# A change to a kernel

A Trainium2 kernel in Tile for eight cores. Each change is traced through the code before it is run; then its result is given, and at the end why.

## The inputs

From the reference program:

~~~python
D_MODEL = 1024
BATCH = 1
SEQ = 512
DEPTH = 1
DEC_BATCH = 1
DEC_SEQ = 1024
PAST_LEN = 128
D_RNN = D_MODEL
N_LRU_HEADS = 8
LRU_BLOCK = D_RNN // N_LRU_HEADS
LRU_C = 8.0
CONV_A_WIDTH = 4
CONV_A_LEFT = 2
D_FNET = D_MODEL // 2
N_FNET_GROUPS = 4
FNET_GROUP = D_FNET // N_FNET_GROUPS
D_FF = 2816
CONV_F_WIDTH = 3
CONV_F_LEFT = 1
N_MOD = 6
RMS_EPS = 1e-6
D_IN = 2 * D_RNN + D_FNET + 2 * D_MODEL
kernel_name = "hybrid_rglru_fnet_convffn_encoder"
_drawn_inputs = setup_float32
def setup_float32(seed: int = 0) -> dict:
    key = jax.random.key(0)
    ks = jax.random.split(key, 32)
    f32 = jnp.float32
    nrm = lambda k, shape, scale: jax.random.normal(k, shape, f32) * scale
    p = jax.random.uniform(ks[13], (DEPTH, 2, D_RNN), f32, 0.9, 0.999)
    return {
        'x_prompt': nrm(ks[0], (BATCH, SEQ, D_MODEL), 1.0),
        'x_sample': nrm(ks[1], (DEC_BATCH, DEC_SEQ, D_MODEL), 1.0),
        'c_prompt': nrm(ks[2], (BATCH, D_MODEL), 1.0),
        'c_sample': nrm(ks[3], (DEC_BATCH, D_MODEL), 1.0),
        'w_ada': nrm(ks[4], (DEPTH, D_MODEL, N_MOD * D_MODEL), D_MODEL ** -0.5),
        'b_ada': nrm(ks[5], (DEPTH, N_MOD * D_MODEL), 0.02),
        'g_pre_mix': 1.0 + nrm(ks[6], (DEPTH, D_MODEL), 0.02),
        'w_in': nrm(ks[7], (DEPTH, D_MODEL, D_IN), D_MODEL ** -0.5),
        'conv_w': nrm(ks[8], (DEPTH, CONV_A_WIDTH, D_RNN), CONV_A_WIDTH ** -0.5),
        'conv_b': nrm(ks[9], (DEPTH, D_RNN), 0.02),
        'w_lru_a': nrm(ks[10], (DEPTH, 2, N_LRU_HEADS, LRU_BLOCK, LRU_BLOCK), LRU_BLOCK ** -0.5),
        'b_lru_a': nrm(ks[11], (DEPTH, 2, D_RNN), 0.02),
        'w_lru_x': nrm(ks[12], (DEPTH, 2, N_LRU_HEADS, LRU_BLOCK, LRU_BLOCK), LRU_BLOCK ** -0.5),
        'b_lru_x': nrm(ks[14], (DEPTH, 2, D_RNN), 0.02),
        'lru_lambda': jnp.log(p) - jnp.log1p(-p),
        'w_a_out': nrm(ks[15], (DEPTH, D_RNN, D_MODEL), D_RNN ** -0.5),
        'w_b_out': nrm(ks[16], (DEPTH, D_FNET, D_MODEL), D_FNET ** -0.5),
        'w_o': nrm(ks[17], (DEPTH, D_MODEL, D_MODEL), D_MODEL ** -0.5),
        'g_post_mix': 1.0 + nrm(ks[18], (DEPTH, D_MODEL), 0.02),
        'g_pre_ffn': 1.0 + nrm(ks[19], (DEPTH, D_MODEL), 0.02),
        'w_up': nrm(ks[20], (DEPTH, D_MODEL, 2 * D_FF), D_MODEL ** -0.5),
        'ffn_conv_w': nrm(ks[21], (DEPTH, CONV_F_WIDTH, 2 * D_FF), CONV_F_WIDTH ** -0.5),
        'ffn_conv_b': nrm(ks[22], (DEPTH, 2 * D_FF), 0.02),
        'w_down': nrm(ks[23], (DEPTH, D_FF, D_MODEL), D_FF ** -0.5),
        'g_post_ffn': 1.0 + nrm(ks[24], (DEPTH, D_MODEL), 0.02),
    }
def setup_float32(seed=0):
    import zlib
    import numpy as np
    out = dict(_drawn_inputs(seed))
    spreads = {}
    factors = {'g_pre_mix': 4.285,
     'conv_b': 2.863,
     'b_lru_a': 8.0,
     'b_lru_x': 8.0,
     'g_post_mix': 5.209,
     'g_pre_ffn': 13.772,
     'ffn_conv_b': 16.051,
     'g_post_ffn': 20.907}
    for name, (base, spread) in spreads.items():
        noise = np.random.default_rng([zlib.crc32(name.encode()), seed]).standard_normal(out[name].shape)
        drawn = base * np.exp(spread * noise) if base else spread * noise
        out[name] = __import__('jax').numpy.asarray(drawn.astype(out[name].dtype))
    for name, factor in factors.items():
        out[name] = (out[name] * factor).astype(out[name].dtype)
    return out
def setup_inputs():
    return {k: jnp.asarray(v).astype(jnp.bfloat16) for k, v in setup_float32(0).items()}
~~~

## The kernel

This version passes the check below. Parts that the changes do not touch are left out, as marked.

~~~python
from contextlib import ExitStack
import ml_dtypes
import numpy as np
# ... lines 4 to 9 stand in the diff
OP = mybir.AluOpType
GROUPS = [list(range(8))]
CORES = ("core_a", "core_b", "hbm")
D = 1024
NS, NP = 1024, 512
WS, WP = NS // 8 + 2, NP // 8 + 2
W = WS + WP
DFF = 2816
NFT = DFF // 128
EPS = 1e-6
# ... lines 20 to 29 left out
def _dft_tables():
    bf = ml_dtypes.bfloat16
    def seq(n, per):
# ... lines 33 to 44 left out
    both = np.concatenate([seq(NS, NS // 8), seq(NP, NP // 8)], 1)
    return both.astype(bf), ch.astype(bf)
# ... lines 47 to 52 left out
    return m.reshape(8 * 128, 4).astype(ml_dtypes.bfloat16)
class InOrder:
    def __init__(self, tc, eng):
        self.tc, self.eng = tc, eng
    def __getattr__(self, name):
        fn = getattr(self.eng, name)
        def call(*args, **kwargs):
            return self.tc.keep_in_program_order(fn(*args, **kwargs))
# ... lines 61 to 68 stand in the diff
    mask_d = nc.inline_tensor(_halo_mask(), name="halo_mask_tbl")
# ... lines 70 to 75 stand in the diff
    with ExitStack() as es:
        const = es.enter_context(tc.sbuf_pool(name="const", bufs=1))
        wts = es.enter_context(tc.sbuf_pool(name="wts", bufs=1))
        mid = es.enter_context(tc.sbuf_pool(name="mid", bufs=1))
        s1es = ExitStack()
        s1 = s1es.enter_context(tc.sbuf_pool(name="s1", bufs=1))
        mm = s1.tile([128, 2, 1536], BF, name="mm")
        gya = s1.tile([128, 1536], BF, name="gya")
        xas = s1.tile([128, NS + 3], BF, name="xas")
        xap = s1.tile([128, NP + 3], BF, name="xap")
# ... lines 86 to 93 stand in the diff
        s0es = ExitStack()
        s0 = s0es.enter_context(tc.sbuf_pool(name="s0", bufs=1))
        crow = const.tile([16, 128], BF, name="crow")
        ACT.dma_start(out=crow[0:8, :], in_=ins["c_sample"][0, :].rearrange("(k p) -> k p", p=128))
        ACT.dma_start(out=crow[8:16, :], in_=ins["c_prompt"][0, :].rearrange("(k p) -> k p", p=128))
        idb = const.tile([128, 128], BF, name="idb")
        ACT.dma_start(out=idb[:], in_=idb_d[:, :])
        lamb = const.tile([128, 2], BF, name="lamb")
        with nc.allow_non_contiguous_dma("two columns"):
            ACT.dma_start(out=lamb[:], in_=ins["lru_lambda"][0, :, :].rearrange("d p -> p d"))
# ... lines 104 to 109 stand in the diff
            in_=wada[0, :, bass.ds(pid * 256, 256)].rearrange("(k p) n -> p k n", p=128),
        )
        xin = []
        for c in range(3):
            t = s0.tile([128, 4, D], BF, name=f"xin{c}")
            xin.append(t)
        def load_x(c, h):
            hs = slice(2 * h, 2 * h + 2)
            SP.dma_start(out=xin[c][:, hs, :],
# ... lines 119 to 121 left out
        v1row = const.tile([56, 128], BF, name="v1row")
        v2row = const.tile([9, 128], BF, name="v2row")
        v3row = const.tile([24, 128], BF, name="v3row")
        POOL.dma_start(out=v1row[0:48, :], in_=ins["b_ada"][0, :].rearrange("(k p) -> k p", p=128))
        POOL.dma_start(out=v1row[48:56, :], in_=ins["g_pre_mix"][0, :].rearrange("(k p) -> k p", p=128))
        idf = const.tile([16, 16], F32, name="idf")
        POOL.dma_start(out=idf[:], in_=idf_d[:, :])
        def win_cols(base, n, at):
            SP.dma_start(
                out=wall[:, :, at : at + n],
                in_=win[0, :, bass.ds(pid * n + base, n)].rearrange("(k p) n -> p k n", p=128),
            )
        load_x(1, 0)
        for t, n in ((xas, NS), (xap, NP)):
            POOL.memset(t[:, 0:2], 0.0)
            POOL.memset(t[:, n + 2 : n + 3], 0.0)
        for gi in range(3):
            for lo, n in ((0, 128), (WS, 64)):
                POOL.memset(send[:, 0:1, gi, lo : lo + 1], 0.0)
# ... lines 141 to 148 stand in the diff
        pt = ps1.enter_context(tc.psum_pool(name="pt", bufs=3))
        pm = ps1.enter_context(tc.psum_pool(name="pm", bufs=4))
        px = ps1.enter_context(tc.psum_pool(name="px", bufs=1))
        POOL.dma_start(out=v2row[0:4, :], in_=ins["conv_w"][0, :, :])
        POOL.dma_start(out=v2row[4:5, :], in_=ins["conv_b"][:, :])
        POOL.dma_start(out=v2row[5:7, :], in_=ins["b_lru_a"][0, :, :])
        POOL.dma_start(out=v2row[7:9, :], in_=ins["b_lru_x"][0, :, :])
        sel = const.tile([2, 2, 128], BF, name="sel")
# ... lines 157 to 162 stand in the diff
        DVE.tensor_scalar(csb[:], csl[:], 0.5, None, OP.mult)
        cps = px.tile([128, 16], BF, name="px")
        PE.transpose(cps[:], csb[:], idb[0:16, 0:16])
# ... lines 166 to 183 stand in the diff
                PE.matmul(mps[:], cTv[:, k, :], wt[:, k, :], start=(k == 0), stop=(k == 7))
            mrow = const.tile([2, n], F32, name=f"mrow{n}")
            DVE.tensor_copy(mrow[:], mps[:])
            for g in gated:
                DVE.tensor_copy(g, mrow[0:1, 0:1])
            with tc.collective(replica_groups=GROUPS, shared_outs=[gathered[:]], sems=1) as cc:
                (recv,) = cc.sems
                inc = cc.remote_dma_broadcast_einops(
                    gathered[:], mrow[:], remote_sem=recv, repeat="R p f -> S (R p) f"
# ... lines 193 to 199 stand in the diff
        DVE.tensor_copy(vT[:], vps[:])
# ... lines 201 to 214 stand in the diff
            in_=wada[0, :, bass.ds(pid * 512 + 2048, 512)].rearrange("(k p) n -> p k n", p=128),
        )
        dft = s1.tile([128, 8 * 2 * WS + 4 * 2 * WP], BF, name="dft")
        SP.dma_start(out=dft[:], in_=dft_d[bass.ds(pid * 128, 128), :])
        dft_s = dft[:, 0 : 8 * 2 * WS].rearrange("p (t n) -> p t n", t=8)
        dft_p = dft[:, 8 * 2 * WS :].rearrange("p (t n) -> p t n", t=4)
        chan = s1.tile([128, 256], BF, name="chan")
        SP.dma_start(out=chan[:], in_=chan_d[:, :])
        xos = s0.tile([128, D], BF, name="xos")
        xop = s0.tile([64, D], BF, name="xop")
        xoh = s0.tile([4, D], BF, name="xoh")
        SP.dma_start(out=xos[:], in_=xs[0, bass.ds(pid * 128, 128), :])
        SP.dma_start(out=xop[:], in_=xp[0, bass.ds(pid * 64, 64), :])
        wA = wts.tile([128, 8, D], BF, name="wA", tag="ta")
        wB = wts.tile([128, 4, D], BF, name="wB", tag="tb")
        wO = wts.tile([128, 8, D], BF, name="wO", tag="to")
        SP.dma_start(out=wA[:], in_=ins["w_a_out"][0].rearrange("(k p) n -> p k n", p=128))
        SP.dma_start(out=wB[:], in_=ins["w_b_out"][0].rearrange("(k p) n -> p k n", p=128))
        SP.dma_start(out=wO[:], in_=ins["w_o"][0].rearrange("(k p) n -> p k n", p=128))
        wup_blocks = [(0, 4), (4, 4), (8, 4), (12, 4), (16, 4), (20, 2)]
        wupv = ins["w_up"][0].rearrange("(k p) n -> p k n", p=128)
        def load_up(pool, b, n):
            t = pool.tile([128, 2, 8, n * 128], BF, name=f"wup{b}", tag=f"up{b}")
            for g in range(2):
                c0 = g * DFF + b * 128
                SP.dma_start(out=t[:, g], in_=wupv[:, :, c0 : c0 + n * 128])
            return t
        ssq = s1.tile([128, 12], F32, name="ssq")
        rln = s1.tile([128, 12], F32, name="rln")
        rstd = s1.tile([128, 12], F32, name="rstd")
        dgp = s0es.enter_context(tc.sbuf_pool(name="dgp", bufs=4))
# ... lines 246 to 252 stand in the diff
                    DVE.scalar_tensor_tensor(mm[:, 1, 0:D], xin[c][:, t, :], 1.0, xin[c][:, t, :],
                                             OP.mult, OP.mult, accum_out=ssq[:, i : i + 1])
            sl = slice(c * 4 + 2 * h, c * 4 + 2 * h + 2)
            ACT.activation(rln[:, sl], ssq[:, sl], AF.Sqrt, scale=1.0 / D, bias=eps_t[:])
            DVE.reciprocal(rstd[:, sl], rln[:, sl])
            for t in range(2 * h, 2 * h + 2):
                i = c * 4 + t
                dg = dgp.tile([128, 128], BF, name="dg")
                DVE.tensor_scalar(dg[:], idb[:], rstd[:, i : i + 1], None, OP.mult)
                for kh in range(2):
                    tp = pt.tile([128, 4, 128], F32, name="tp")
                    for k in range(4):
                        kk = kh * 4 + k
                        PE.matmul(tp[:, k, :], xin[c][:, t, kk * 128 : (kk + 1) * 128], dg[:],
                                  start=True, stop=True)
                    dst = hT[:, kh * 4 : kh * 4 + 4, i * 128 : (i + 1) * 128]
                    if kh == 0:
                        ACT.copy(dst, tp[:])
                    else:
                        DVE.tensor_copy(dst, tp[:])
        norm_half(0, 0)
        norm_half(0, 1)
        mp = px.tile([128, 2, 16], F32, name="px")
        for j in range(2):
            PE.transpose(mp[:, j, :], g1[:, j * 128 : (j + 1) * 128], idf[:])
        mv = mp[:].rearrange("p j (m r s) -> p m s r j", m=2, r=4, s=2)
        shb = const.tile([128, 2, 8], BF, name="shb")
        a1 = const.tile([128, 2, 8], F32, name="a1")
        bview = lambda o: (bada[:, o : o + 8].rearrange("p (r j) -> p r j", j=2)
                           .unsqueeze(1).broadcast_to([128, 2, 4, 2]))
        DVE.tensor_tensor(a1[:].rearrange("p s (r j) -> p s r j", j=2), mv[:, 1], bview(8), OP.add)
        DVE.scalar_tensor_tensor(a1[:], a1[:], 1.0, gpre.unsqueeze(1).broadcast_to([128, 2, 8]),
                                 OP.add, OP.mult)
# ... lines 286 to 295 stand in the diff
                for k in range(8):
                    PE.matmul(ups[:, g, :], wall[:, k, cols[g] : cols[g] + 128], shv[:, k, :],
# ... lines 298 to 310 stand in the diff
                in_=ins[n][0, :].rearrange("(k p) -> k p", p=128),
            )
        POOL.dma_start(out=xoh[0:1, :], in_=xs[0, bass.ds((pid * 128 + 1023) % 1024, 1), :])
        POOL.dma_start(out=xoh[1:2, :], in_=xs[0, bass.ds((pid * 128 + 128) % 1024, 1), :])
        POOL.dma_start(out=xoh[2:3, :], in_=xp[0, bass.ds((pid * 64 + 511) % 512, 1), :])
        POOL.dma_start(out=xoh[3:4, :], in_=xp[0, bass.ds((pid * 64 + 64) % 512, 1), :])
        mask = const.tile([128, 4], BF, name="mask")
        POOL.dma_start(out=mask[:], in_=mask_d[bass.ds(pid * 128, 128), :])
        frow = s1.tile([88, 2, 128], BF, name="frow")
        fcw = ins["ffn_conv_w"]
        POOL.dma_start(out=frow[:, 0, :], in_=fcw[0, 0:2, :].rearrange("t (c p) -> (t c) p", p=128))
        POOL.dma_start(out=frow[0:44, 1, :], in_=fcw[0, 2, :].rearrange("(c p) -> c p", p=128))
        POOL.dma_start(
            out=frow[44:88, 1, :], in_=ins["ffn_conv_b"][0, :].rearrange("(c p) -> c p", p=128)
        )
# ... lines 326 to 332 stand in the diff
            for k in range(8):
                PE.matmul(pa[:], wsel(c)[:, k, 0:128], hT[:, k, c * 512 : (c + 1) * 512],
                          start=(k == 0), stop=(k == 7))
            dstx = xap[:, 2 : 2 + NP] if c == 2 else xas[:, 2 + c * 512 : 2 + (c + 1) * 512]
# ... lines 337 to 349 stand in the diff
        DVE.tensor_copy(vT2[:], vps2[:])
        convw, convb = vT2[:, 0:4], vT2[:, 4:5]
        half_b = const.tile([128, 4], F32, name="half_b")
        DVE.tensor_scalar(half_b[:], vT2[:, 5:9], 0.5, None, OP.mult)
        cdiag = const.tile([128, 4, 128], BF, name="cdiag")
        for t in range(4):
            DVE.tensor_scalar(cdiag[:, t, :], idb[:], convw[:, t : t + 1], None, OP.mult)
        ix = mid.tile([128, 2, 1536], BF, name="ix", tag="yb")
        def lru_conv(c):
            buf, o = (xap, 0) if c == 2 else (xas, c * 512)
            pc = pm.tile([128, 512], F32, name="pm")
            for t in range(4):
                PE.matmul(pc[:], cdiag[:, t, :], buf[:, o + t : o + t + 512],
                          start=(t == 0), stop=(t == 3))
            DVE.tensor_scalar(xc[:, c * 512 : (c + 1) * 512], pc[:], convb, None, OP.add)
        def lru_gates(c):
            cs = slice(c * 512, (c + 1) * 512)
            for g in range(2):
                for d in range(2):
                    pg = pm.tile([128, 512], F32, name="pm")
                    PE.matmul(pg[:], wlru[:, g, d, :], xc[:, cs], start=True, stop=True)
                    dst = thr if g == 0 else thi
                    ACT.activation(dst[:, d, cs], pg[:], AF.Tanh, scale=0.5,
                                   bias=half_b[:, 2 * g + d : 2 * g + d + 1])
            DVE.scalar_tensor_tensor(ix[:, :, cs], thi[:, :, cs], 1.0,
                                     xc[:, cs].unsqueeze(1).broadcast_to([128, 2, 512]),
                                     OP.add, OP.mult)
        aa = thr
        hh = mm
        def lru_decay(cs, n):
            for d in range(2):
                a2 = s1.tile([128, n], F32, name=f"a2{n}")
                ACT.activation(a2[:], thr[:, d, cs], AF.Exp, scale=sp8[:, d : d + 1],
                               bias=sp8[:, d : d + 1])
                DVE.tensor_scalar(mm[:, d, cs], a2[:], 1.0, 1.0, OP.min, OP.subtract)
# ... lines 385 to 391 stand in the diff
                    DVE.tensor_tensor_scan(hh[:, 0, lo:hi], aa[:, 0, lo:hi], ix[:, 0, lo:hi], 0.0,
                                           OP.mult, OP.add)
                else:
                    rev = lambda t: t[:, 1, lo:hi][:, ::-1]
                    DVE.tensor_tensor_scan(rev(hh), rev(aa), rev(ix), 0.0, OP.mult, OP.add)
            DVE.tensor_add(hh[:, 0, lo:hi], hh[:, 0, lo:hi], hh[:, 1, lo:hi])
        norm_half(2, 0)
        proj_xa(0)
        norm_half(2, 1)
# ... lines 401 to 406 stand in the diff
        bias_cols(1, 4)
        DVE.tensor_scalar(hub[:], ub[:, 2:4, :], 0.5, None, OP.mult)
# ... lines 409 to 418 stand in the diff
        lru_conv(2)
        lru_decay(slice(0, NS), NS)
        g2 = const.tile([16, 512], F32, name="g2")
        mod_part(wa2, 512, g2)
        lru_gates(2)
        proj_xb(2)
        lru_decay(slice(NS, NS + NP), NP)
        xT = mid.tile([128, 8, W], BF, name="xT")
        p1 = pt.tile([128, 8, 128], BF, name="tp")
        for k in range(8):
            PE.transpose(p1[:, k, :], xos[:, k * 128 : (k + 1) * 128], idb[:])
        DVE.tensor_copy(xT[:, :, 1:129], p1[:])
        p2 = pt.tile([128, 8, 64], BF, name="tp")
        for k in range(8):
            PE.transpose(p2[:, k, :], xop[:, k * 128 : (k + 1) * 128], idb[0:64, 0:64])
        DVE.tensor_copy(xT[:, :, WS + 1 : WS + 65], p2[:])
        p3 = pt.tile([128, 8, 4], BF, name="tp")
        for k in range(8):
            PE.transpose(p3[:, k, :], xoh[:, k * 128 : (k + 1) * 128], idb[0:4, 0:4])
        DVE.tensor_copy(xT[:, :, 0:1], p3[:, :, 0:1])
        DVE.tensor_copy(xT[:, :, 129:131], p3[:, :, 1:3])
        DVE.tensor_copy(xT[:, :, W - 1 : W], p3[:, :, 3:4])
        s0es.close()
        s1b = s1es.enter_context(tc.sbuf_pool(name="s1b", bufs=1, reuse_waits="tile"))
        xbg = s1b.tile([128, 8, 768], BF, name="xbg")
        with tc.collective(replica_groups=GROUPS, shared_outs=[xbg[:]], sems=1) as cc:
            (recv,) = cc.sems
            inc = cc.remote_dma_broadcast_einops(
# ... lines 447 to 457 stand in the diff
        def win_halo(gi):
            v = send[:, :, gi, :]
            for lo, n in ((0, 128), (WS, 64)):
                POOL.tensor_copy(v[:, 1:8, lo : lo + 1], v[:, 0:7, lo + n : lo + n + 1])
# ... lines 462 to 491 stand in the diff
        DVE.tensor_mul(mp, hh[:, 0, NS:].rearrange("p (b n) -> p b n", n=64),
                       gya[:, NS:].rearrange("p (b n) -> p b n", n=64))
        win_halo(0)
        own = mid.tile([128, 8, 3 * W], BF, name="own", tag="own")
        with tc.collective(replica_groups=GROUPS, shared_outs=[own[:]], sems=1) as cc:
            (recv,) = cc.sems
            inc = cc.remote_dma_broadcast_einops(
                own[:], send[:].rearrange("p b g w -> p b (g w)"), remote_sem=recv,
                rearrange="R p S f -> S p R f")
            POOL.memset(mm[0:1, 0, 0:1], 0.0)
# ... lines 502 to 514 stand in the diff
            pf2 = pm.tile([128, W], F32, name="pm")
            for lo, src, n in ((0, 0, WS), (WS, 2 * WS, WP)):
                for q in range(2):
                    PE.matmul(pf2[:, lo : lo + n], chan[:, q * 128 : (q + 1) * 128],
                              pq[:, m, src + q * n : src + (q + 1) * n],
                              start=(q == 0), stop=(q == 1))
            ACT.copy(FT[:, m, :], pf2[:])
        for m in range(4):
# ... lines 523 to 552 stand in the diff
            pb = pm.tile([128, W], F32, name="pm")
            for k in range(4):
                PE.matmul(pb[:], wB[:, k, j * 128 : (j + 1) * 128], FT[:, k, :],
                          start=(k == 0), stop=(k == 3))
            ACT.copy(yb[:, j, :], pb[:])
        ps1.close()
        s1es.close()
        s2 = es.enter_context(tc.sbuf_pool(name="s2", bufs=1, reuse_waits="tile"))
        wup = {}
        for b, n in wup_blocks:
            wup[b] = load_up(s2, b, n)
        wd = []
        wdv = ins["w_down"][0].rearrange("(k p) n -> p k n", p=128)
        for b, n, pool, tag in ((0, 8, wts, "ta"), (8, 8, wts, "to"), (16, 4, wts, "tb"), (20, 2, s2, "td")):
            t = pool.tile([128, n, D], BF, name=f"wd{b}", tag=tag)
            for i in range(0, n, 4):
                e = min(i + 4, n)
                SP.dma_start(out=t[:, i:e, :], in_=wdv[:, b + i : b + e, :])
            wd += [t[:, i, :] for i in range(n)]
        ps2 = ExitStack()
        pm = ps2.enter_context(tc.psum_pool(name="pm2", bufs=5))
# ... lines 574 to 576 left out
        mg = s2.tile([128, 8, W], BF, name="mg")
        x1 = s2.tile([128, 8, W], BF, name="x1")
        h2 = s2.tile([128, 8, W], BF, name="h2")
        wins = ((0, WS), (WS, WP))
        og = [s2.tile([128, 8, n], BF, name=f"og{gi}", tag=f"og{gi}") for gi, (lo, n) in enumerate(wins)]
        sq = [s2.tile([128, 8, n], BF, name=f"sq{gi}", tag=f"sq{gi}") for gi, (lo, n) in enumerate(wins)]
        def mix_merge(gi):
            lo, n = wins[gi]
            sl = slice(lo, lo + n)
            for j in range(8):
                pa = pm.tile([128, n], F32, name="pm")
                for k in range(8):
                    PE.matmul(pa[:], wA[:, k, j * 128 : (j + 1) * 128], own[:, k, sl],
# ... lines 590 to 592 left out
                DVE.tensor_mul(t2[:], yb[:, j, sl], own[:, j, 2 * W + lo : 2 * W + lo + n])
                DVE.tensor_mul(t1[:], pa[:], own[:, j, W + lo : W + lo + n])
                DVE.tensor_add(mg[:, j, sl], t1[:], t2[:])
        def mix_out(gi):
            lo, n = wins[gi]
            for j in range(8):
                po = pm.tile([128, n], F32, name="pm")
                for k in range(8):
                    PE.matmul(po[:], wO[:, k, j * 128 : (j + 1) * 128], mg[:, k, lo : lo + n],
                              start=(k == 0), stop=(k == 7))
                ACT.activation(sq[gi][:, j, :], po[:], AF.Square)
                if gi:
                    ACT.mul(og[gi][:, j, :], po[:], mo2[:, 0, gi, j : j + 1])
                else:
                    DVE.tensor_scalar(og[gi][:, j, :], po[:], mo2[:, 0, gi, j : j + 1], None, OP.mult)
        def inv_rms(gi, nm):
            lo, n = wins[gi]
# ... lines 610 to 618 left out
        def norm_mix(gi):
            lo, n = wins[gi]
# ... lines 621 to 631 left out
        def norm_ffn(gi):
            lo, n = wins[gi]
            r2 = inv_rms(gi, "rb")
            for h in range(2):
# ... lines 636 to 638 left out
                for j in range(4 * h, 4 * h + 4):
                    sc, sh = mo2[:, 2, gi, j : j + 1], mo2[:, 1, gi, j : j + 1]
                    if j in (2, 3, 5):
                        ACT.activation(h2[:, j, lo : lo + n], og[gi][:, j, :], AF.Identity,
                                       scale=sc, bias=sh)
# ... lines 644 to 650 left out
        def up_tile(b, i, lo, n):
            ct = b + i
            res = []
            for g in range(2):
                pu = pm.tile([128, n], F32, name="pm")
# ... lines 656 to 660 left out
                ACT.activation(t0[:], pu[:, 1 : n - 1], AF.Identity,
                               scale=fv[:, 0, 44 + ci : 45 + ci], bias=fv[:, 1, 44 + ci : 45 + ci])
                DVE.scalar_tensor_tensor(t0[:], pu[:, 0 : n - 2], fv[:, 0, ci : ci + 1], t0[:],
                                         OP.mult, OP.add)
                DVE.scalar_tensor_tensor(t0[:], pu[:, 2:n], fv[:, 1, ci : ci + 1], t0[:],
                                         OP.mult, OP.add)
                res.append(t0)
            gl = wk.tile([128, n - 2], BF, name="gl")
            ACT.activation(gl[:], res[1][:], AF.Gelu_apprx_tanh)
            DVE.tensor_mul(f[:, ct, lo : lo + n - 2], res[0][:], gl[:])
# ... lines 671 to 690 left out
        for gi, (lo, n) in enumerate(((0, 128), (WS, 64))):
            xr = s2.tile([n, D], BF, name=f"x1t{gi}")
            q1 = pr.tile([n, D], BF, name="pr")
            for k in range(8):
                PE.transpose(q1[:, k * 128 : (k + 1) * 128], x1[:, k, lo + 1 : lo + 1 + n], idb[:])
            ACT.copy(xr[:], q1[:])
            x1t.append(xr)
        toks = ((0, 128), (WS, 64))
        fg = [s2.tile([128, 8, n], BF, name=f"fg{gi}", tag=f"og{gi}") for gi, (lo, n) in enumerate(toks)]
        fq = [s2.tile([128, 8, n], BF, name=f"fq{gi}", tag=f"sq{gi}") for gi, (lo, n) in enumerate(toks)]
        qt = [None, None]
        ss = [None, None]
        def down_cols(gi, j):
            lo, n = toks[gi]
            pd = pm.tile([128, n], F32, name="pm")
            for k in range(NFT):
                PE.matmul(pd[:], wd[k][:, j * 128 : (j + 1) * 128], f[:, k, lo : lo + n],
                          start=(k == 0), stop=(k == NFT - 1))
            DVE.tensor_scalar(fg[gi][:, j, :], pd[:], mo2[:, 3, gi, j : j + 1], None, OP.mult)
            ACT.activation(fq[gi][:, j, :], pd[:], AF.Square)
        def tail_cols(gi, j):
            n = toks[gi][1]
            if j == 0:
                qt[gi] = pr.tile([n, D], BF, name="pr")
                ss[gi] = ps.tile([n, 1], F32, name="ps")
            PE.matmul(ss[gi][:], fq[gi][:, j, :], ones_b[:, 0:1], start=(j == 0), stop=(j == 7))
            PE.transpose(qt[gi][:, j * 128 : (j + 1) * 128], fg[gi][:, j, :], idb[:])
# ... lines 718 to 744 stand in the diff
~~~

## The check

Each version is built for the chip and then run in the instruction-level simulator with its race detector on. The run must end, and the outputs must be finite and agree with the reference within bounds. A version can fail by a data race, a semaphore race, a deadlock, NaN or inf, wrong values, a read of memory that it has not written, or a refusal by the build. The simulator fills memory that was never written with NaN and refuses most reads of bytes that still belong to an earlier tile. Tile gives a tile its slot at its first write; tiles of one tag take their slots in the order in which the code first writes them, while other ready work may be reordered; a deadlock over slots is found when the kernel is built.

## Change 1, to the kernel above

~~~diff
--- before.py
+++ after.py
@@ -4,6 +4,11 @@
 import concourse.bass as bass
 import concourse.tile as tile
 from concourse import mybir
+from concourse.replica_groups import (
+    CoreAddress,
+    get_dma_mask_from_physical,
+    logical_to_physical_core_id,
+)
 BF = mybir.dt.bfloat16
 F32 = mybir.dt.float32
 AF = mybir.ActivationFunctionType
@@ -61,8 +66,8 @@
         return call
 def kernel(tc: tile.TileContext, ins: dict, outs: list) -> None:
     nc = tc.nc
-    DVE, ACT, SP = nc.vector, nc.scalar, nc.sync
-    PE, POOL = InOrder(tc, nc.tensor), InOrder(tc, nc.gpsimd)
+    DVE, ACT = nc.vector, nc.scalar
+    PE, POOL, SP = InOrder(tc, nc.tensor), InOrder(tc, nc.gpsimd), InOrder(tc, nc.sync)
     dft_np, chan_np = _dft_tables()
     dft_d = nc.inline_tensor(dft_np, name="dft_seq_tbl")
     chan_d = nc.inline_tensor(chan_np, name="dft_chan_tbl")
@@ -70,6 +75,7 @@
     idb_d = nc.inline_tensor(np.eye(128).astype(ml_dtypes.bfloat16), name="ident_b_tbl")
     idf_d = nc.inline_tensor(np.eye(16).astype(np.float32), name="ident_f_tbl")
     pid = nc.partition_id()
+    grp, odd = pid // 2, pid % 2
     xs, xp = ins["x_sample"], ins["x_prompt"]
     wada, win = ins["w_ada"], ins["w_in"]
     xsrc = [xs[0, 0:512, :], xs[0, 512:1024, :], xp[0, :, :]]
@@ -86,8 +92,8 @@
         xc = s1.tile([128, 1536], BF, name="xc")
         wlru = s1.tile([128, 2, 2, 128], BF, name="wlru")
         hT = s1.tile([128, 8, 1536], BF, name="hT")
-        wall = s1.tile([128, 8, 576], BF, name="wall")
-        ws = s1.tile([128, 8, 576], BF, name="ws")
+        wall = s1.tile([128, 8, 640], BF, name="wall")
+        ws = s1.tile([128, 8, 640], BF, name="ws")
         thr = mid.tile([128, 2, 1536], F32, name="thr", tag="own")
         thi = s1.tile([128, 2, 1536], BF, name="thi")
         send = s1.tile([128, 8, 3, W], BF, name="send")
@@ -104,6 +110,7 @@
         warm = const.tile([1, 1], F32, name="warm")
         DVE.memset(warm[:], 0.0)
         ACT.activation(warm[:], warm[:], AF.Tanh)
+        warm2 = const.tile([1, 1], F32, name="warm2")
         wa1 = s0.tile([128, 8, 256], BF, name="wa1")
         SP.dma_start(
             out=wa1[:],
@@ -141,8 +148,6 @@
                 POOL.memset(send[:, 7:8, gi, lo + n + 1 : lo + n + 2], 0.0)
         ones_b = const.tile([128, 128], BF, name="ones_b")
         POOL.memset(ones_b[:], 1.0)
-        neghalf = const.tile([128, 8], F32, name="neghalf")
-        POOL.memset(neghalf[:], -0.5)
         eps_t = const.tile([128, 1], F32, name="eps_t")
         POOL.memset(eps_t[:], EPS)
         ps1 = ExitStack()
@@ -157,6 +162,7 @@
         POOL.tensor_copy(sel[:], idb[0:2, 0:2].unsqueeze(2).broadcast_to([2, 2, 128]))
         csig = const.tile([16, 128], F32, name="csig")
         ACT.activation(csig[:], crow[:], AF.Tanh, scale=0.5)
+        ACT.activation(warm2[:], csig[0:1, 0:1], AF.Sqrt, scale=0.0)
         csl = const.tile([16, 128], F32, name="csl")
         DVE.scalar_tensor_tensor(csl[:], csig[:], 1.0, crow[:], OP.add, OP.mult)
         csb = const.tile([16, 128], BF, name="csb")
@@ -166,18 +172,6 @@
         cT = const.tile([128, 16], BF, name="cT")
         DVE.tensor_copy(cT[:], cps[:])
         cTv = cT[:].rearrange("p (s k) -> p k s", s=2)
-        sp4 = const.tile([128, 2], F32, name="sp4")
-        sp8 = const.tile([128, 2], F32, name="sp8")
-        spt = const.tile([128, 2], F32, name="spt")
-        spm = const.tile([128, 2], F32, name="spm")
-        DVE.tensor_scalar(spm[:], lamb[:], -1.0, 0.0, OP.mult, OP.max)
-        spa = const.tile([128, 2], F32, name="spa")
-        DVE.scalar_tensor_tensor(spa[:], spm[:], -2.0, lamb[:], OP.mult, OP.subtract)
-        ACT.activation(spt[:], spa[:], AF.Exp)
-        ACT.activation(spt[:], spt[:], AF.Ln, bias=1.0)
-        DVE.tensor_add(spt[:], spt[:], spm[:])
-        DVE.tensor_scalar(sp4[:], spt[:], -4.0, None, OP.mult)
-        DVE.tensor_scalar(sp8[:], spt[:], -8.0, None, OP.mult)
         def mod_part(wt, n, gathered, gated=()):
             mps = px.tile([2, n], F32, name="px")
             for k in range(8):
@@ -193,7 +187,7 @@
                 )
                 cc.wait_inc(recv, inc, acquire=[gathered[:]])
         g1 = const.tile([16, 256], F32, name="g1")
-        mod_part(wa1, 256, g1, gated=(xin[1][0:1, 2, 0:1], wall[0:1, 0, 0:1]))
+        mod_part(wa1, 256, g1, gated=(xin[1][0:1, 2, 0:1],))
         vT = const.tile([128, 56], F32, name="vT")
         vps = px.tile([128, 56], BF, name="px")
         PE.transpose(vps[:], v1row[:], idb[0:56, 0:56])
@@ -201,14 +195,17 @@
         bada, gpre = vT[:, 0:48], vT[:, 48:56]
         load_x(1, 1)
         win_cols(0, 128, 0)
-        win_cols(2048, 64, 128)
+        SP.dma_start(
+            out=wall[:, :, 128:256],
+            in_=win[0, :, bass.ds(grp * 128 + 2048, 128)].rearrange("(k p) n -> p k n", p=128),
+        )
         load_x(2, 0)
         load_x(2, 1)
         SP.dma_start(out=wlru[:, 0], in_=ins["w_lru_a"][0, :, 0].rearrange("d i j -> i d j"))
         SP.dma_start(out=wlru[:, 1], in_=ins["w_lru_x"][0, :, 0].rearrange("d i j -> i d j"))
-        win_cols(2560, 128, 320)
-        win_cols(1024, 128, 192)
-        win_cols(3584, 128, 448)
+        win_cols(2560, 128, 384)
+        win_cols(1024, 128, 256)
+        win_cols(3584, 128, 512)
         wa2 = s0.tile([128, 8, 512], BF, name="wa2")
         SP.dma_start(
             out=wa2[:],
@@ -246,7 +243,7 @@
         def norm_half(c, h):
             for t in range(2 * h, 2 * h + 2):
                 i = c * 4 + t
-                if i not in (3, 5, 7):
+                if i not in (1, 3, 5, 7):
                     ACT.activation(mm[:, 0, 0:D], xin[c][:, t, :], AF.Square,
                                    accum_out=ssq[:, i : i + 1])
                 else:
@@ -286,10 +283,10 @@
         DVE.tensor_tensor(shb[:].rearrange("p s (r j) -> p s r j", j=2), mv[:, 0], bview(0), OP.add)
         shv = shb[:].rearrange("p s k -> p k s")
         for k in range(8):
-            DVE.tensor_scalar(ws[:, k, 0:192], wall[:, k, 0:192], a1[:, 0, k : k + 1], None, OP.mult)
+            DVE.tensor_scalar(ws[:, k, 0:256], wall[:, k, 0:256], a1[:, 0, k : k + 1], None, OP.mult)
         ub = const.tile([128, 4, 2], F32, name="ub")
         hub = const.tile([128, 2, 2], F32, name="hub")
-        cols = (0, 192, 320, 448)
+        cols = (0, 256, 384, 512)
         def bias_cols(g0, g1):
             ups = px.tile([128, 4, 2], F32, name="px")
             for g in range(g0, g1):
@@ -298,13 +295,13 @@
                               start=(k == 0), stop=(k == 7))
             DVE.tensor_copy(ub[:, g0:g1, :], ups[:, g0:g1, :])
         bias_cols(0, 1)
-        rps = pm.tile([2, 64], F32, name="pm")
+        rps = pm.tile([2, 128], F32, name="pm")
         for k in range(8):
-            PE.matmul(rps[:], shv[:, k, :], wall[:, k, 128:192], start=(k == 0), stop=(k == 7))
-        xbrow = const.tile([2, 64], BF, name="xbrow")
+            PE.matmul(rps[:], shv[:, k, :], wall[:, k, 128:256], start=(k == 0), stop=(k == 7))
+        xbrow = const.tile([2, 128], BF, name="xbrow")
         DVE.tensor_copy(xbrow[:], rps[:])
         for k in range(8):
-            POOL.tensor_scalar(wall[:, k, 0:192], wall[:, k, 0:192], a1[:, 1, k : k + 1], None, OP.mult)
+            POOL.tensor_scalar(wall[:, k, 0:256], wall[:, k, 0:256], a1[:, 1, k : k + 1], None, OP.mult)
         for i, n in enumerate(["g_post_mix", "g_pre_ffn", "g_post_ffn"]):
             POOL.dma_start(
                 out=v3row[8 * i : 8 * i + 8, :],
@@ -326,7 +323,7 @@
         wsel = lambda c: wall if c == 2 else ws
         norm_half(1, 0)
         norm_half(1, 1)
-        xbo = s1.tile([128, 12, 64], BF, name="xbo")
+        xbo = s1.tile([128, 6, 128], BF, name="xbo")
         def proj_xa(c):
             seq = 1 if c == 2 else 0
             pa = pm.tile([128, 512], F32, name="pm")
@@ -337,13 +334,14 @@
             ACT.activation(dstx, pa[:], AF.Identity, bias=ub[:, 0, seq : seq + 1])
         def proj_xb(c):
             seq = 1 if c == 2 else 0
-            pb = pm.tile([128, 4, 64], F32, name="pm")
-            for t in range(4):
+            pb = pm.tile([128, 2, 128], F32, name="pm")
+            for t in range(2):
                 PE.matmul(pb[:, t, :], sel[:, seq, :], xbrow[:], start=True, stop=False)
                 for k in range(8):
-                    PE.matmul(pb[:, t, :], hT[:, k, (c * 4 + t) * 128 : (c * 4 + t + 1) * 128],
-                              wsel(c)[:, k, 128:192], start=False, stop=(k == 7))
-            DVE.tensor_copy(xbo[:, c * 4 : c * 4 + 4, :], pb[:])
+                    PE.matmul(pb[:, t, :],
+                              hT[:, k, bass.ds(odd * 128 + (c * 4 + 2 * t) * 128, 128)],
+                              wsel(c)[:, k, 128:256], start=False, stop=(k == 7))
+            DVE.tensor_copy(xbo[:, c * 2 : c * 2 + 2, :], pb[:])
         vT2 = const.tile([128, 9], F32, name="vT2")
         vps2 = px.tile([128, 9], BF, name="px")
         PE.transpose(vps2[:], v2row[:], idb[0:9, 0:9])
@@ -385,7 +383,6 @@
                 ACT.activation(aa[:, d, cs], thr[:, d, cs], AF.Exp, scale=sp4[:, d : d + 1],
                                bias=sp4[:, d : d + 1])
         def lru_scan(lo, hi):
-            ACT.activation(mm[:, :, lo:hi], mm[:, :, lo:hi], AF.Sqrt, scale=-0.25)
             for d in range(2):
                 DVE.tensor_mul(ix[:, d, lo:hi], ix[:, d, lo:hi], mm[:, d, lo:hi])
                 if d == 0:
@@ -401,6 +398,18 @@
         proj_xa(1)
         lru_conv(0)
         proj_xb(0)
+        sp4 = const.tile([128, 2], F32, name="sp4")
+        sp8 = const.tile([128, 2], F32, name="sp8")
+        spt = const.tile([128, 2], F32, name="spt")
+        spm = const.tile([128, 2], F32, name="spm")
+        DVE.tensor_scalar(spm[:], lamb[:], -1.0, 0.0, OP.mult, OP.max)
+        spa = const.tile([128, 2], F32, name="spa")
+        DVE.scalar_tensor_tensor(spa[:], spm[:], -2.0, lamb[:], OP.mult, OP.subtract)
+        ACT.activation(spt[:], spa[:], AF.Exp)
+        ACT.activation(spt[:], spt[:], AF.Ln, bias=1.0)
+        DVE.tensor_add(spt[:], spt[:], spm[:])
+        DVE.tensor_scalar(sp4[:], spt[:], -4.0, None, OP.mult)
+        DVE.tensor_scalar(sp8[:], spt[:], -8.0, None, OP.mult)
         lru_gates(0)
         proj_xa(2)
         lru_conv(1)
@@ -409,10 +418,10 @@
         for s, t in ((0, ws), (1, wall)):
             for k in range(8):
                 if s:
-                    POOL.tensor_scalar(t[:, k, 192:576], wall[:, k, 192:576], a1[:, s, k : k + 1],
+                    POOL.tensor_scalar(t[:, k, 256:640], wall[:, k, 256:640], a1[:, s, k : k + 1],
                                        None, OP.mult)
                 else:
-                    DVE.tensor_scalar(t[:, k, 192:576], wall[:, k, 192:576], a1[:, s, k : k + 1],
+                    DVE.tensor_scalar(t[:, k, 256:640], wall[:, k, 256:640], a1[:, s, k : k + 1],
                                       None, OP.mult)
         proj_xb(1)
         lru_gates(1)
@@ -447,11 +456,6 @@
                 xbg[:], xbo[:].rearrange("p t c -> p (t c)"), remote_sem=recv,
                 repeat="R p f -> S p R f")
             cc.wait_inc(recv, inc, acquire=[xbg[:]])
-        xbc = s1b.tile([128, 4, 12, 128], BF, name="xbc")
-        xbv = xbg[:].rearrange("p (m r) (t c) -> p m t r c", r=2, c=64)
-        for m in range(4):
-            for r in range(2):
-                POOL.tensor_copy(xbc[:, m, :, r * 64 : r * 64 + 64], xbv[:, m, :, r, :])
         def win_views(gi):
             v = send[:, :, gi, :]
             return v[:, :, 1 : 1 + 128], v[:, :, WS + 1 : WS + 65]
@@ -462,30 +466,59 @@
                 POOL.tensor_copy(v[:, 0:7, lo + n + 1 : lo + n + 2], v[:, 1:8, lo + 1 : lo + 2])
         def proj_rest(gi, c):
             seq = 1 if c == 2 else 0
-            pp = pm.tile([128, 512], F32, name="pm")
-            wc = (192, 320, 448)[gi]
+            pp = (pt if gi == 0 else pm).tile([128, 512], F32, name=("tp" if gi == 0 else "pm"))
+            wc = (256, 384, 512)[gi]
             for k in range(8):
                 PE.matmul(pp[:], wsel(c)[:, k, wc : wc + 128], hT[:, k, c * 512 : (c + 1) * 512],
                           start=(k == 0), stop=(k == 7))
             if gi == 0:
-                ACT.activation(gya[:, c * 512 : (c + 1) * 512], pp[:], AF.Gelu_apprx_tanh,
-                               bias=ub[:, 1, seq : seq + 1])
+                tc.keep_in_program_order(
+                    ACT.activation(gya[:, c * 512 : (c + 1) * 512], pp[:], AF.Gelu_apprx_tanh,
+                                   bias=ub[:, 1, seq : seq + 1]))
             else:
                 ms, mp = win_views(gi)
                 dst = mp if c == 2 else ms[:, c * 4 : c * 4 + 4, :]
                 n = 64 if c == 2 else 128
-                ACT.activation(dst, pp[:].rearrange("p (b n) -> p b n", n=n), AF.Tanh, scale=0.5,
-                               bias=hub[:, gi - 1, seq : seq + 1])
+                tc.keep_in_program_order(
+                    ACT.activation(dst, pp[:].rearrange("p (b n) -> p b n", n=n), AF.Tanh, scale=0.5,
+                                   bias=hub[:, gi - 1, seq : seq + 1]))
                 DVE.tensor_scalar(dst, dst, 0.5, 0.5, OP.mult, OP.add)
+        for lo, hi in ((0, NS), (NS, NS + NP)):
+            tc.keep_in_program_order(
+                ACT.activation(mm[:, :, lo:hi], mm[:, :, lo:hi], AF.Sqrt, scale=-0.25))
         lru_scan(0, NS)
         lru_scan(NS, NS + NP)
         for c in range(3):
-            proj_rest(1, c)
-        win_halo(1)
-        for gi in (0, 2):
+            proj_rest(0, c)
+        for gi in (1, 2):
             for c in range(3):
                 proj_rest(gi, c)
-        win_halo(2)
+            win_halo(gi)
+            if gi == 1:
+                vT3 = const.tile([128, 24], F32, name="vT3")
+                vps3 = px.tile([128, 24], BF, name="px")
+                PE.transpose(vps3[:], v3row[:], idb[0:24, 0:24])
+                DVE.tensor_copy(vT3[:], vps3[:])
+                gpost, gpre2, gpost2 = (vT3[:, 8 * i : 8 * i + 8] for i in range(3))
+                mp2 = px.tile([128, 4, 16], F32, name="px")
+                for j in range(4):
+                    PE.transpose(mp2[:, j, :], g2[:, j * 128 : (j + 1) * 128], idf[:])
+                mv2 = mp2[:].rearrange("p j (m r s) -> p m s r j", m=4, r=2, s=2)
+                mo2 = const.tile([128, 4, 2, 8], F32, name="mo2")
+                for m in range(4):
+                    DVE.tensor_tensor(
+                        mo2[:, m].rearrange("p s (r j) -> p s r j", j=4), mv2[:, m],
+                        bada[:, 16 + 8 * m : 24 + 8 * m].rearrange("p (r j) -> p r j", j=4)
+                        .unsqueeze(1).broadcast_to([128, 2, 2, 4]), OP.add)
+                both = lambda v: v.unsqueeze(1).broadcast_to([128, 2, 8])
+                DVE.tensor_mul(mo2[:, 0], mo2[:, 0], both(gpost))
+                DVE.scalar_tensor_tensor(mo2[:, 2], mo2[:, 2], 1.0, both(gpre2), OP.add, OP.mult)
+                DVE.tensor_mul(mo2[:, 3], mo2[:, 3], both(gpost2))
+                fv = const.tile([128, 2, 88], F32, name="fv")
+                for i in range(2):
+                    fp = px.tile([128, 88], BF, name="px")
+                    PE.transpose(fp[:], frow[:, i, :], idb[0:88, 0:88])
+                    DVE.tensor_copy(fv[:, i, :], fp[:])
         ms, mp = win_views(0)
         DVE.tensor_mul(ms, hh[:, 0, 0:NS].rearrange("p (b n) -> p b n", n=128),
                        gya[:, 0:NS].rearrange("p (b n) -> p b n", n=128))
@@ -502,13 +535,15 @@
             cc.wait_inc(recv, inc, acquire=[own[:]])
         pq = s1b.tile([128, 4, 2 * W], BF, name="pq")
         FT = mid.tile([128, 4, W], BF, name="FT")
+        def xbs(m, t):
+            return xbg[:, 2 * m + t % 2, (t // 2) * 128 : (t // 2 + 1) * 128]
         def dft_seq(m):
             pf = pm.tile([128, 2 * W], F32, name="pm")
             for t in range(8):
-                PE.matmul(pf[:, 0 : 2 * WS], xbc[:, m, t, :], dft_s[:, t, :],
+                PE.matmul(pf[:, 0 : 2 * WS], xbs(m, t), dft_s[:, t, :],
                           start=(t == 0), stop=(t == 7))
             for t in range(4):
-                PE.matmul(pf[:, 2 * WS :], xbc[:, m, 8 + t, :], dft_p[:, t, :],
+                PE.matmul(pf[:, 2 * WS :], xbs(m, 8 + t), dft_p[:, t, :],
                           start=(t == 0), stop=(t == 3))
             DVE.tensor_copy(pq[:, m, :], pf[:])
         def dft_chan(m):
@@ -523,30 +558,6 @@
             dft_seq(m)
             if m:
                 dft_chan(m - 1)
-        vT3 = const.tile([128, 24], F32, name="vT3")
-        vps3 = px.tile([128, 24], BF, name="px")
-        PE.transpose(vps3[:], v3row[:], idb[0:24, 0:24])
-        DVE.tensor_copy(vT3[:], vps3[:])
-        gpost, gpre2, gpost2 = (vT3[:, 8 * i : 8 * i + 8] for i in range(3))
-        mp2 = px.tile([128, 4, 16], F32, name="px")
-        for j in range(4):
-            PE.transpose(mp2[:, j, :], g2[:, j * 128 : (j + 1) * 128], idf[:])
-        mv2 = mp2[:].rearrange("p j (m r s) -> p m s r j", m=4, r=2, s=2)
-        mo2 = const.tile([128, 4, 2, 8], F32, name="mo2")
-        for m in range(4):
-            DVE.tensor_tensor(
-                mo2[:, m].rearrange("p s (r j) -> p s r j", j=4), mv2[:, m],
-                bada[:, 16 + 8 * m : 24 + 8 * m].rearrange("p (r j) -> p r j", j=4)
-                .unsqueeze(1).broadcast_to([128, 2, 2, 4]), OP.add)
-        both = lambda v: v.unsqueeze(1).broadcast_to([128, 2, 8])
-        DVE.tensor_mul(mo2[:, 0], mo2[:, 0], both(gpost))
-        DVE.scalar_tensor_tensor(mo2[:, 2], mo2[:, 2], 1.0, both(gpre2), OP.add, OP.mult)
-        DVE.tensor_mul(mo2[:, 3], mo2[:, 3], both(gpost2))
-        fv = const.tile([128, 2, 88], F32, name="fv")
-        for i in range(2):
-            fp = px.tile([128, 88], BF, name="px")
-            PE.transpose(fp[:], frow[:, i, :], idb[0:88, 0:88])
-            DVE.tensor_copy(fv[:, i, :], fp[:])
         dft_chan(3)
         yb = mid.tile([128, 8, W], BF, name="yb", tag="yb")
         for j in range(8):
@@ -718,27 +729,49 @@
         def finish(gi):
             n = toks[gi][1]
             rr = s2.tile([n, 1], F32, name=f"rr{gi}")
-            DVE.tensor_scalar(rr[:], ss[gi][:], 1.0 / D, EPS, OP.mult, OP.add)
-            POOL.tensor_tensor(rr[:], rr[:], neghalf[0:n, 0:1], OP.pow)
+            ACT.activation(rr[:], ss[gi][:], AF.Sqrt, scale=1.0 / D, bias=eps_t[0:n])
+            DVE.reciprocal(rr[:], rr[:])
             y = s2.tile([n, D], BF, name=f"y{gi}")
             DVE.scalar_tensor_tensor(y[:], qt[gi][:], rr[:], x1t[gi][:], OP.mult, OP.add)
-            yall = s2.tile([n, 8, D], BF, name=f"yall{gi}", tag=("up0", "up4")[gi])
-            with tc.collective(replica_groups=GROUPS, shared_outs=[yall[:]], sems=1) as cc:
-                (recv,) = cc.sems
-                inc = cc.remote_dma_broadcast_einops(yall[:], y[:], remote_sem=recv,
-                                                     repeat="R p f -> S p R f")
-                cc.wait_inc(recv, inc, acquire=[yall[:]])
-            SP.dma_start(out=outs[1 - gi][0].rearrange("(r p) d -> p r d", p=n), in_=yall[:])
-        for j in range(8):
-            down_cols(0, j)
-            if j:
-                tail_cols(0, j - 1)
-        down_cols(1, 0)
-        tail_cols(0, 7)
-        finish(0)
-        for j in range(1, 8):
-            down_cols(1, j)
-            tail_cols(1, j - 1)
-        tail_cols(1, 7)
-        finish(1)
+            return y
+        yall = [s2.tile([n, 8, D], BF, name=f"yall{gi}", tag=("up0", "up4")[gi])
+                for gi, (lo, n) in enumerate(toks)]
+        def route(arm, r):
+            first = arm.logical - arm.logical % 8
+            dst = logical_to_physical_core_id(first, arm.node_id_4)
+            src = logical_to_physical_core_id(first + r, arm.node_id_4)
+            return get_dma_mask_from_physical(src, dst), CoreAddress.from_physical(dst)
+        def to_rank0(cc, gi, y):
+            for arm in tc.SwitchCoreId([mybir.EngineType.Pool]):
+                r = arm.logical % 8
+                if r:
+                    mask, to = route(arm, r)
+                    cc.remote_dma(yall[gi][:, r, :], y[:], remote_sem=cc.sems[gi], pid=to.pnc,
+                                  routing_id=to.rid, dma_engine_mask=mask)
+                else:
+                    if gi == 0:
+                        cc.wait_entry_barrier(synchronizes=[])
+                    total = sum(route(arm, q)[0].bit_count() for q in range(1, 8))
+                    cc.wait_inc(cc.sems[gi], total, acquire=[yall[gi][:, 1:8, :]])
+        def store(gi, y):
+            n = toks[gi][1]
+            rows = outs[1 - gi][0].rearrange("(r p) d -> p r d", p=n)
+            SP.dma_start(out=rows[:, 0, :], in_=y[:])
+            SP.dma_start(out=rows[:, 1:8, :], in_=yall[gi][:, 1:8, :])
+        with tc.collective(replica_groups=GROUPS, shared_outs=[t[:] for t in yall], sems=2) as cc:
+            for j in range(8):
+                down_cols(0, j)
+                if j:
+                    tail_cols(0, j - 1)
+            down_cols(1, 0)
+            tail_cols(0, 7)
+            y0 = finish(0)
+            for j in range(1, 8):
+                down_cols(1, j)
+                tail_cols(1, j - 1)
+            tail_cols(1, 7)
+            y1 = finish(1)
+            for gi, y in enumerate((y0, y1)):
+                to_rank0(cc, gi, y)
+                store(gi, y)
         ps2.close()
~~~

### Trace

1. The hunks, in order.
 - Imports `CoreAddress` and the two routing helpers. `SP` becomes `InOrder`. New `grp, odd = pid // 2, pid % 2`.
 - `wall` and `ws` grow from 576 to 640 columns. `warm2` is added and `neghalf` removed.
 - The `sp4`/`sp8` block moves later, and `mod_part(wa1…)` loses the `wall` gate.
 - F-Net columns become 128 per core pair; the later column offsets become 256, 384, 512.
 - Token tile 1 moves its square to DVE. `rps`, `xbrow`, `xbo` and `pb` are reshaped, with a register offset into `hT`.
 - Sqrt leaves `lru_scan`, and several ACT instructions are kept in order. `proj_rest(0, ·)` uses tag `tp`, and the `vT3`/`mo2`/`fv` block moves earlier.
 - `xbc` goes; `xbs` reads `xbg` directly.
 - `finish` uses Sqrt plus reciprocal. The output broadcasts become sends to rank 0, with `store` on every core.

2. Space. `wall` and `ws` each gain 64·8·2 = 1024 bytes per partition, 2 KiB in all. Removing `xbc` frees 4·12·128·2 = 12288 bytes in the later pool. `xbo` stays at 768 elements. The growth is small.

3. Weight columns. Core 5 loads `grp * 128 + 2048` = 2304 to 2431 into `wall[:, :, 128:256]`. The next three blocks land at 384, 256 and 512, and `cols = (0, 256, 384, 512)` and `wc = (256, 384, 512)[gi]` agree. Does a scaling reach raw columns early? `bias_cols(0, 1)` and `rps` read columns 0 to 255 before POOL scales `wall[:, k, 0:256]`. `bias_cols(1, 4)` precedes the loop over 256:640. In that loop s=0 fills `ws` before s=1 overwrites `wall`. Values are right.

4. F-Net layout. On core 5 `odd` is 1. First trip c=0, t=0 reads `hT` columns 128 to 255, token tile 1, into `xbo[:, 0]`. A middle trip c=1, t=1 reads tile 7 into index 3. The last, c=2, t=1, reads tile 11, columns 1408 to 1535, inside 1536, into index 5. The reader `xbg[:, 2 * m + t % 2, (t // 2) * 128 : …]` for tile 7, m=2 picks core 5, index 3. They match.

5. PSUM of `proj_xb`. `pb` is 2·128·4 = 1024 bytes, one bank. Does the start of t=1 damage t=0? The Trainium skill's PSUM page says the clear takes written bits and not data. Group 0 has already ended with `stop=(k == 7)` on an in-order engine, and its data stays. The operands are [2,128] by [2,128], then [128,128] by [128,128].

6. Register offset on PE. Can `hT` be read before its writer? All `norm_half` calls precede `proj_xb(0)` in the code, and no later line writes `hT`, so even a dependency over the whole tile has only earlier writers. That orders it.

7. Moved definitions. `sp4` and `sp8` are now written before `lru_gates(0)`, and `lru_decay` is first called after `lru_conv(2)`. `mod_part(wa2, 512, g2)` precedes the moved `mp2` block; `v3row` and `frow` are loaded earlier. Uses of `neghalf` in left-out lines cannot be seen. `warm2` computes Sqrt of 0·csig = 0, finite.

8. Sqrt on `mm`. Both halves are written by `lru_decay` before the two ordered Sqrts, and `lru_scan` then multiplies by `mm` and overwrites it as `hh`. Each element gets one Sqrt, as before. The input is (min(a2,1) − 1)·(−0.25), never negative.

9. Slots and orders. `proj_rest(0, 0..2)` takes three `tp` slots after `p1`, `p2`, `p3`, which DVE copies release. `px` has one slot: `vps3`, `mp2`, `fp`, `fp`, each read by DVE before the next is written. Can the ordered ACT chain wait on later PE work? Its Sqrt needs `lru_gates(2)`, issued earlier on PE; then Gelu and Tanh follow the PE order. No cycle appears.

10. SP order. The gated `load_x(1, 1)` waits for `mrow`, which needs `wa1`, queued on SP before it. The `wup` and `wd` loads wait for `s1` and `wts` readers issued earlier in code than the stores. No SP entry waits for a later one.

11. `finish`. Sqrt reads `ss` from PSUM with bias `eps_t[0:n]`, shape [n,1], and DVE takes the reciprocal; mean square plus EPS is positive. The DVE combination has only `qt` in PSUM, one PSUM tensor input.

12. Send to rank 0. For gi=0, core r runs `cc.remote_dma(yall[gi][:, r, :], y[:], …)`, writing slice r of `yall` on the core named `to`, which is rank 0. Slices 1 to 7 are thus filled there. The wait total sums the mask bits of q=1 to 7, each through the same `route` as its sender, and gi=0 and gi=1 use separate semaphores. Can the store on rank 0 run early? `wait_inc(…, acquire=[yall[gi][:, 1:8, :]])` stands in its arm, and slice 0 comes from `y`. Rank 0 is served.

13. Who writes `yall` on core 3? Its arm takes `if r:` and writes only rank 0's memory. No sender addresses core 3, and the acquire stands only in the `else` arm. Yet `store` is outside the switch: `SP.dma_start(out=rows[:, 1:8, :], in_=yall[gi][:, 1:8, :])` runs on all eight cores. On core 3 that DMA reads 7·1024 elements per partition, on 128 partitions for gi=0 and 64 for gi=1.

14. What do those bytes hold? `yall0` carries tag `up0` and `yall1` tag `up4`, whose previous holders are `wup0` and `wup4`, loaded with w_up columns. Removing the broadcast `repeat="R p f -> S p R f"` took away the write that filled every core's `yall`. So on ranks 1 to 7 the source is another tile's data or fill, never written under the name `yall`. `shared_outs` names the tile, but no printed line stores into it there. Which core's output is compared is not printed; the refusal of such a read does not depend on it.

15. Weighing. The earlier places close. The unguarded `store` is met on seven cores on every schedule. A refusal of the read would come before any comparison of values. The doubt is whether `shared_outs` counts as a write on receivers without a sender; in that case, with only rank 0 compared, the version would pass. The forecast is a read of memory still holding `wup0`'s data.

Verdict before the run: it reads memory that it has not written, or goes out of bounds (chance of passing: 42 in 100).

### Result

The version read memory that it had not written, or went out of bounds.

~~~text
concourse.bass_interp.WorkerFailure: Worker process crashed during simulation: 2 (exit code 1), 3 (exit code 1), 4 (exit code 1), 5 (exit code 1), 6 (exit code 1), 7 (exit code 1)
Worker 2 raised RuntimeError: Attempt to read data for sbuf tensor yall0_2375 (id: 236) accessed memory that's potentially conflicting with
- wup0_1088 (line 234, id: 97)
(The other workers' errors are in this exception's `raised`, and on stderr.)
~~~

## Trying a fix

Steps 13 and 14 found this fault: the message's `yall0` over `wup0` is the gi=0 read in `store`, refused on worker 2. It lists workers 2 to 7. The store belongs in the rank 0 arm, for both gi, after the acquire; Pool already switches there.

~~~diff
--- before.py
+++ after.py
@@ -754,9 +754,10 @@
                     total = sum(route(arm, q)[0].bit_count() for q in range(1, 8))
                     cc.wait_inc(cc.sems[gi], total, acquire=[yall[gi][:, 1:8, :]])
+                    store(gi, y)
         def store(gi, y):
             n = toks[gi][1]
             rows = outs[1 - gi][0].rearrange("(r p) d -> p r d", p=n)
-            SP.dma_start(out=rows[:, 0, :], in_=y[:])
-            SP.dma_start(out=rows[:, 1:8, :], in_=yall[gi][:, 1:8, :])
+            nc.gpsimd.dma_start(out=rows[:, 0, :], in_=y[:])
+            nc.gpsimd.dma_start(out=rows[:, 1:8, :], in_=yall[gi][:, 1:8, :])
         with tc.collective(replica_groups=GROUPS, shared_outs=[t[:] for t in yall], sems=2) as cc:
             for j in range(8):
@@ -774,4 +775,3 @@
             for gi, y in enumerate((y0, y1)):
                 to_rank0(cc, gi, y)
-                store(gi, y)
         ps2.close()
~~~

Ranks 1 to 7 no longer read `yall`; on rank 0 the reads follow the acquire in the same arm and wait for that arm's count. The Pool queue of rank 0 sends nothing, so its waiting holds back no peer. The risks are that the check compares outputs of other ranks, which now stay unwritten, that local DMAs in an arm of the switch are refused, or a hidden race in the sends. Chance of passing: 66 in 100.

The patched version passed the check.

The pass confirms the cause, and the patch cures it: only rank 0 reads `yall[gi]`, behind its own acquire. It also shows that the check accepts ranks 1 to 7 storing nothing; the patched version was not run on a chip. The stores give up `SP` and its program order. "The Pool queue of rank 0 sends nothing" is true only of data, and of this last collective alone: that queue sends in the earlier broadcasts.

## Why change 1 failed

The check refuses most reads of bytes that still belong to an earlier tile. Before the change the broadcast with `repeat="R p f -> S p R f"` filled `yall` on every core, and its acquire made the store wait.

The new `wait_inc` cannot protect the other cores: a dependent after the join waits for the largest count over the arms, and the join pads the rest up to it, so that wait is met with no data landed.

On a chip (not run), the other cores would store leftover `w_up` bytes into `outs`. Whether that harms the result is unclear, because which core's output counts is not printed.

The trace in hindsight. Steps 13 and 14 decided it and hold.

The message settles the doubt in step 15: naming the tile in `shared_outs` does not count as a write on a core without a sender. It names six workers against step 15's "seven cores"; by the printed code core 7 runs the same store, and no printed line shows why it is not listed.

Step 12's account of rank 0 agrees with the patched version, which keeps those sends and that wait. Step 7 left the unseen uses of `neghalf` open, and the pass shows no such trouble. No second fault showed.

To carry over. When an all-core broadcast becomes sends to one rank, list every later reader of the receive buffer and check that each one runs only on a core where the bytes it reads have been written, by a sender or by the core itself. A count padded at the join of a switch can be met on a core where no bytes arrived.
